# A change to a kernel

A Trainium2 kernel in Tile for eight cores. Each change is traced through the code before it is run; then its result is given, and at the end why.

## The inputs

From the reference program:

~~~python
D_MODEL = 1024
BATCH = 1
SEQ = 1024
DEPTH = 1
CHUNK = 64
HG_HEADS = 8
HG_DK = 64
HG_DV = 64
HG_WIDTH = HG_HEADS * HG_DK
CONV_WIDTH = 512
CONV_K = 3
N_BRANCH = 2
PEER_HEADS = 8
PEER_NKEYS = 128
PEER_N = PEER_NKEYS * PEER_NKEYS
PEER_QDIM = 256
PEER_HALF = PEER_QDIM // 2
PEER_TOPK = 16
PEER_BLOCK = 128
EPS = 1e-6
IN_SPLITS = [HG_WIDTH] * 4 + [CONV_WIDTH] * 3 + [N_BRANCH * D_MODEL]
IN_COLS = sum(IN_SPLITS)
kernel_name = "hybrid_hgrn2_shortconv_peer_block"
_drawn_inputs = setup_float32
def setup_float32(seed: int = 0) -> dict:
    key = jax.random.key(0)
    ks = jax.random.split(key, 18)
    f32 = jnp.float32
    nrm = lambda k, shape, scale: jax.random.normal(k, shape, f32) * scale
    gain = lambda k, shape: 1.0 + 0.02 * jax.random.normal(k, shape, f32)
    return {
        "x": jax.random.normal(ks[0], (BATCH, SEQ, D_MODEL), f32),
        "norm_mix_g": gain(ks[1], (DEPTH, D_MODEL)),
        "w_in": nrm(ks[2], (DEPTH, D_MODEL, IN_COLS), D_MODEL ** -0.5),
        "hg_lb_logits": nrm(ks[3], (DEPTH + 1, HG_WIDTH), 0.1),
        "hg_out_norm_g": gain(ks[4], (DEPTH, HG_WIDTH)),
        "conv_w": nrm(ks[5], (DEPTH, CONV_K, CONV_WIDTH), CONV_K ** -0.5),
        "w_branch_hg": nrm(ks[6], (DEPTH, HG_WIDTH, D_MODEL), HG_WIDTH ** -0.5),
        "w_branch_conv": nrm(ks[7], (DEPTH, CONV_WIDTH, D_MODEL), CONV_WIDTH ** -0.5),
        "w_out": nrm(ks[8], (DEPTH, D_MODEL, D_MODEL), D_MODEL ** -0.5),
        "norm_ffn_g": gain(ks[9], (DEPTH, D_MODEL)),
        "peer_w_query": nrm(ks[10], (DEPTH, D_MODEL, PEER_HEADS * PEER_QDIM), D_MODEL ** -0.5),
        "peer_keys1": nrm(ks[11], (DEPTH, PEER_HEADS, PEER_NKEYS, PEER_HALF), PEER_HALF ** -0.5),
        "peer_keys2": nrm(ks[12], (DEPTH, PEER_HEADS, PEER_NKEYS, PEER_HALF), PEER_HALF ** -0.5),
        "peer_u": nrm(ks[13], (DEPTH, PEER_N, D_MODEL), D_MODEL ** -0.5),
        "peer_v": nrm(ks[14], (DEPTH, PEER_N, D_MODEL), PEER_HEADS ** -0.5),
        "norm_final_g": gain(ks[15], (D_MODEL,)),
    }
def setup_float32(seed=0):
    import zlib
    import numpy as np
    out = dict(_drawn_inputs(seed))
    spreads = {}
    factors = {'hg_lb_logits': 4.449,
     'hg_out_norm_g': 11.979,
     'norm_final_g': 23.435,
     'norm_ffn_g': 10.985}
    for name, (base, spread) in spreads.items():
        noise = np.random.default_rng([zlib.crc32(name.encode()), seed]).standard_normal(out[name].shape)
        drawn = base * np.exp(spread * noise) if base else spread * noise
        out[name] = __import__('jax').numpy.asarray(drawn.astype(out[name].dtype))
    for name, factor in factors.items():
        out[name] = (out[name] * factor).astype(out[name].dtype)
    return out
def setup_inputs():
    return {k: jnp.asarray(v).astype(jnp.bfloat16) for k, v in setup_float32(0).items()}
~~~

## The kernel

This version passes the check below. Parts that the changes do not touch are left out, as marked.

~~~python
import contextlib
import numpy as np
import ml_dtypes
import concourse.bass as bass
from concourse import mybir
from concourse.kernels.custom_comms.mesh import (
    tile_mesh_allgather_device,
    tile_mesh_alltoall_device,
    tile_mesh_reducescatter_device,
)
F32 = mybir.dt.float32
F16 = mybir.dt.float16
BF = mybir.dt.bfloat16
I32 = mybir.dt.int32
AF = mybir.ActivationFunctionType
ALU = mybir.AluOpType
AX = mybir.AxisListType
ALL8 = ("core_a", "core_b", "hbm")
GROUPS = [list(range(8))]
EPS = 1e-6
TG = 16
def input_shard_spec():
    return {
        "x": (None, ALL8, None),
        "peer_u": (None, ALL8, None),
        "peer_v": (None, ALL8, None),
        "conv_w": (None, None, ALL8),
        "hg_lb_logits": (None, ALL8),
        "hg_out_norm_g": (None, ALL8),
    }
def kernel(tc, ins, outs):
# ... lines 32 to 39 left out
    masks = np.concatenate([np.tile(m_cross, (1, 4)), np.tile(m_diag, (1, 4))], axis=1).astype(np.uint16)
# ... lines 41 to 43 left out
    c_iotaE = nc.inline_tensor(np.tile(np.repeat(np.arange(128, dtype=np.float16), TG)[None], (128, 1)), name="c_iotaE")
    c_iota512 = nc.inline_tensor(np.tile(np.arange(128, dtype=np.int32)[None], (128, 4)), name="c_iota4")
    c_iotaA = nc.inline_tensor(np.tile(np.repeat(np.arange(16, dtype=np.float16), 16)[None], (128, 1)), name="c_iotaA")
    na = [16 // (a + 1) for a in range(16)]
    offs = np.concatenate([[0], np.cumsum(na)])
    NCAND = int(offs[-1])
    code = np.concatenate([[a * 16 + b for b in range(na[a])] for a in range(16)]).astype(np.int32)
    c_code = nc.inline_tensor(np.tile(code[None], (128, 8)), name="c_code")
# ... lines 52 to 54 left out
    c_blk = nc.inline_tensor(np.kron(np.eye(32), np.ones((4, 4))).astype(np.float32), name="c_blk")
    c_avg = nc.inline_tensor((np.kron(np.eye(2), np.ones((64, 64))) / 64).astype(ml_dtypes.bfloat16), name="c_avg")
    es = contextlib.ExitStack()
    with es:
        cst = es.enter_context(tc.sbuf_pool(name="cst", bufs=1))
        big = es.enter_context(tc.sbuf_pool(name="big", bufs=1))
        p1 = contextlib.ExitStack()
        w1 = p1.enter_context(tc.sbuf_pool(name="w1", bufs=1))
        hp = contextlib.ExitStack()
        H = hp.enter_context(tc.sbuf_pool(name="hg", bufs=1, side="right"))
        pps = contextlib.ExitStack()
        ps = pps.enter_context(tc.psum_pool(name="ps1", bufs=5))
        ptu_pool = pps.enter_context(tc.psum_pool(name="ptu1", bufs=2))
        pst = pps.enter_context(tc.psum_pool(name="pst1", bufs=1))
        win = ins["w_in"]
        x2 = big.tile([128, 1024], F32, name="x2")
        h2own = big.tile([128, 8, 128], F16, name="h2own")
        kT = big.tile([128, 16, 128], BF, name="kT")
        xo = w1.tile([128, 1024], BF, name="xo")
        nc.sync.dma_start(out=xo[:], in_=ins["x"][0, :, :])
        def load_const(src, shape, dt, pool=cst, eng=None):
            t = pool.tile(shape, dt, name=src.name + "_sb")
            (eng or nc.sync).dma_start(out=t[:], in_=src[:, :])
            return t
        nc.scalar.preload_act_table_set("sigmoid_and_others")
        rows = cst.tile([14, 128], BF, name="rows")
        nc.vector.memset(rows[:], 0.0)
        nc.scalar.dma_start(out=rows[0:8, :], in_=ins["norm_mix_g"][0, :].rearrange("(a p) -> a p", p=128))
        idf = load_const(c_idf, [128, 128], F16, eng=nc.scalar)
        idb = load_const(c_idb, [128, 128], BF)
        nc.sync.dma_start(out=rows[8:10, 0:64], in_=ins["hg_lb_logits"][:, :])
        nc.sync.dma_start(out=rows[10:11, 0:64], in_=ins["hg_out_norm_g"][:, :])
        nc.sync.dma_start(out=rows[11:14, 64:128], in_=ins["conv_w"][0, :, :])
        wc = w1.tile([128, 8, 448], BF, name="wc")
        for j, o in ((0, 512), (1, 3072), (6, 1024), (2, 0), (3, 2560), (4, 1536), (5, 2048)):
            nc.sync.dma_start(
                out=wc[:, :, j * 64:(j + 1) * 64],
                in_=win[0, :, bass.ds(pid * 64 + o, 64)].rearrange("(k p) n -> p k n", p=128),
            )
        mhalf = cst.tile([128, 1], F32, name="mhalf")
        nc.gpsimd.memset(mhalf[:], -0.5)
        def rsqrt(dst, src, eps, rr=slice(0, 128), eng=nc.gpsimd):
            eng.tensor_scalar(dst, src, eps, None, ALU.add)
            nc.gpsimd.tensor_tensor(dst, dst, mhalf[rr, :], ALU.pow)
        cols = cst.tile([128, 14], F32, name="cols")
        ss = cst.tile([128, 1], F32, name="ss")
        junk = w1.tile([128, 1024], BF, name="junk")
        nc.scalar.activation(junk[:], xo[:], AF.Square, scale=1.0 / 32, accum_out=ss[:])
        rsqrt(ss[:], ss[:], EPS)
        xn = w1.tile([128, 1024], F16, name="xn", tag="mg")
        nc.vector.tensor_scalar(xn[:], xo[:], ss[:], None, ALU.mult)
        pt = ptu_pool.tile([128, 16], BF, name="pt_rows", tag="tu")
        nc.tensor.transpose(pt[:, 0:14], rows[:], idb[0:14, 0:14])
        nc.vector.tensor_copy(cols[:], pt[:, 0:14])
        hTs = [big.tile([128, 8, 4, 128], F16, name="hT%d" % a, tag="hT%d" % a) for a in range(2)]
        hTo = w1.tile([128, 8, 128], F16, name="hTo")
        with tc.collective(replica_groups=GROUPS, shared_outs=[t[:] for t in hTs], sems=2) as cc:
            for a in range(2):
                pt = ptu_pool.tile([128, 4, 128], F16, name="pt_x", tag="tu")
                for k in range(4):
                    nc.tensor.transpose(pt[:, k, :], xn[:, (a * 4 + k) * 128:(a * 4 + k + 1) * 128], idf[:])
                hto_inst = nc.vector.tensor_mul(hTo[:, a * 4:a * 4 + 4, :], pt[:], cols[:, a * 4:a * 4 + 4].unsqueeze(2).to_broadcast([128, 4, 128]))
                cc.remote_dma_broadcast_einops(hTs[a][:].rearrange("p r k t -> p r (k t)"), hTo[:, a * 4:a * 4 + 4, :].rearrange("p k t -> p (k t)"),
                                               remote_sem=cc.sems[a], repeat="R p f -> S p R f")
            for a in range(2):
                cc.wait_inc(cc.sems[a], 16, acquire=[hTs[a][:]])
        hTk = lambda k, sl: hTs[k // 4][:, sl, k % 4, :]
        def after(inst, dep):
            tc.add_manual_dep(inst.ins, dep.ins.name, mybir.DependencyInfo(mybir.DependencyClass.Sync, mybir.DependencyReason.DATA),
                              reason="order")
        wg = big.tile([128, 8, 2048], BF, name="wg", tag="UT")
        rst_sb = load_const(c_rst, [128, 512], F32, H)
        avg = load_const(c_avg, [128, 128], BF, H)
        masks_sb = load_const(c_masks, [128, 1024], mybir.dt.uint16, H)
        for k in range(8):
            i_ = nc.sync.dma_start(out=wg[:, k, :], in_=win[0, k * 128:(k + 1) * 128, 3584:5632])
            after(i_, hto_inst)
        wab = w1.tile([128, 8, 1024], BF, name="wab")
        wo = w1.tile([128, 8, 1024], BF, name="wo")
        for q in range(4):
            rs_ = slice(q * 2, q * 2 + 2)
            nc.sync.dma_start(out=wab[0:64, rs_, :], in_=ins["w_branch_hg"][0].rearrange("(r p) n -> p r n", p=64)[:, rs_, :])
            nc.sync.dma_start(out=wab[64:128, rs_, :], in_=ins["w_branch_conv"][0].rearrange("(r p) n -> p r n", p=64)[:, rs_, :])
        for q in range(4):
            rs_ = slice(q * 2, q * 2 + 2)
            nc.sync.dma_start(out=wo[:, rs_, :], in_=ins["w_out"][0].rearrange("(k p) n -> p k n", p=128)[:, rs_, :])
        gff = w1.tile([128, 1024], BF, name="gff")
        gfin = cst.tile([128, 256], BF, name="gfin")
        gfi = ins["norm_final_g"][:]
        nc.sync.dma_start(out=gff[:], in_=ins["norm_ffn_g"][0, :].partition_broadcast(128))
        iota4 = load_const(c_iota512, [128, 512], I32)
        iotaA = load_const(c_iotaA, [128, 256], F16)
        codes = load_const(c_code, [128, 8 * NCAND], I32)
        iotaE = load_const(c_iotaE, [128, 128 * TG], F16)
        nc.sync.dma_start(out=gfin[:], in_=bass.AP(tensor=gfi.tensor, offset=gfi.offset, ap=[[0, 32], [256, 4], [1, 256]]))
        blk = load_const(c_blk, [128, 128], F32)
        lb = cst.tile([128, 4], F32, name="lb")
        nc.vector.tensor_sub(lb[0:64, 0:1], cols[0:64, 8:9], cols[0:64, 9:10])
        nc.scalar.activation(lb[0:64, 1:2], lb[0:64, 0:1], AF.Sigmoid)
        nc.scalar.activation(lb[0:64, 2:3], lb[0:64, 0:1], AF.Sigmoid, scale=-1.0)
        nc.vector.tensor_scalar(lb[0:64, 3:4], lb[0:64, 2:3], -1.0, None, ALU.mult)
        nc.vector.tensor_copy(lb[64:128, :], lb[0:64, :])
        gh = cst.tile([128, 1], F32, name="gh")
        nc.vector.tensor_scalar(gh[0:64, :], cols[0:64, 10:11], 0.5, None, ALU.mult)
        nc.vector.tensor_copy(gh[64:128, :], gh[0:64, :])
        qs = H.tile([128, 512], F32, name="qs")
        sg = H.tile([128, 512], F32, name="sg", tag="T1")
        tq = H.tile([128, 512], F32, name="tq", tag="T2")
        gc = H.tile([64, 1024], F32, name="gc")
        chs = H.tile([128, 1024], F16, name="chs")
        ccs = H.tile([128, 1024], F16, name="ccs")
        u = H.tile([128, 1026], F16, name="u")
        v = H.tile([128, 8, 64], F16, name="v")
        vm = H.tile([128, 8, 4, 64], F16, name="vm")
        PT = H.tile([128, 8, 128], F16, name="PT")
        Y = w1.tile([128, 8, 128], F16, name="Y", tag="Y")
        Yr = w1.tile([128, 8, 128], F16, name="Yr", tag="Yr")
        zer = cst.tile([128, 64], F16, name="zer")
        px = cst.tile([128, 17], F32, name="px")
        dw = cst.tile([128, 3, 64], F16, name="dw")
        nc.gpsimd.memset(u[64:128, 0:2], 0.0)
        nc.gpsimd.memset(vm[:], 0.0)
        nc.gpsimd.memset(PT[:], 0.0)
        epsb = cst.tile([128, 1], F32, name="epsb")
        nc.gpsimd.memset(epsb[:], EPS * 256.0)
        nc.gpsimd.memset(zer[:], 0.0)
        nc.gpsimd.memset(px[:, 0:1], 1.0)
        for j in range(3):
            nc.vector.tensor_scalar(dw[64:128, j, :], idf[64:128, 64:128], cols[64:128, 11 + j:12 + j], None, ALU.mult)
        def proj(c0, n, p=None, ks=range(8)):
            p = p or ps.tile([128, 512], F32, name="p_proj", tag="mm")
            for k in ks:
                nc.tensor.matmul(p[:], wc[:, k, c0:c0 + 128], hTk(k, slice(n * 4, (n + 1) * 4)), start=(k == 0), stop=(k == 7))
            return p
        pf = [proj(0, n, None, range(4)) for n in range(2)]
# ... lines 190 to 192 left out
        lf = H.tile([128, 512], F32, name="lf", tag="T0")
        kk = H.tile([128, 512], F32, name="kk")
        b = H.tile([128, 512], F32, name="b")
# ... lines 196 to 200 left out
        eb = H.tile([128, 512], F32, name="eb")
        d1 = H.tile([128, 512], F32, name="d1", tag="T3")
        d2 = H.tile([128, 512], F32, name="d2", tag="T4")
        d3 = H.tile([128, 512], F32, name="d3", tag="T1")
        e3 = H.tile([128, 512], F32, name="e3", tag="T5")
        qe = H.tile([128, 512], F16, name="qe")
        qf = H.tile([128, 512], F16, name="qf")
        kd = H.tile([128, 512], F16, name="kd")
        q1 = H.tile([128, 512], F16, name="q1")
        k1 = H.tile([128, 512], F16, name="k1")
        q2 = H.tile([128, 512], F32, name="q2", tag="T0")
        k2 = H.tile([128, 512], F32, name="k2", tag="T2")
        pv = ps.tile([128, 512], F32, name="p_v", tag="mm")
# ... lines 214 to 230 left out
        kdT = H.tile([128, 4, 2, 64], F16, name="kdT")
        ptk = pst.tile([128, 4, 128], F16, name="ptk", tag="tp")
# ... lines 233 to 235 left out
        for n in range(2):
            r0 = n * 64
            sl = slice(n * 512, (n + 1) * 512)
            pq = proj(128, n)
            nc.scalar.activation(tq[r0:r0 + 64, :], pq[0:64, :], AF.Tanh, scale=0.5)
            nc.vector.scalar_tensor_tensor(qs[r0:r0 + 64, :], tq[r0:r0 + 64, :], 1.0, pq[0:64, :], ALU.add, ALU.mult)
            nc.scalar.copy(ccs[64:128, sl], pq[64:128, :])
        nc.scalar.activation(eb[:], b[:], AF.Exp)
        nc.vector.tensor_mul(q2[:], qs[:], e3[:])
        nc.vector.tensor_mul(k2[:], kk[:], d3[:])
        dec = H.tile([128, 32, 16], F32, name="dec")
        ebl = eb[:].rearrange("p (c t) -> p c t", t=32)[:, :, 31]
        d2v = d2[:].rearrange("p (c t) -> p c t", t=32)
        bm = b32[:, :, 15:16].to_broadcast([128, 16, 16])
        nc.gpsimd.tensor_sub(d2v[:, :, 0:16], bm, b32[:, :, 0:16])
        nc.gpsimd.tensor_sub(d2v[:, :, 16:32], b32[:, :, 16:32], bm)
        nc.scalar.activation(d2[:], d2[:], AF.Exp)
        nc.gpsimd.tensor_copy(dec[:], ebl.unsqueeze(1).to_broadcast([128, 32, 16]))
        nc.gpsimd.memset(dec[:, :, 0:1], 0.0)
        nc.gpsimd.tensor_mul(k1[:], kk[:], d2[:])
        nc.gpsimd.tensor_mul(q1[:], qs[:], d2[:])
        S16 = H.tile([128, 64, 16], F16, name="S16")
        for eh in range(2):
            pu = ps.tile([128, 32, 16], F32, name="p_u", tag="mm")
            for h in range(2):
                for j in range(4):
                    nc.tensor.matmul(pu[h * 64:h * 64 + 64, :, 4 * j:4 * j + 4].rearrange("p e c -> p c e"), kdT[:, j, h, :],
                                     vm[:, h * 4 + j, :, eh * 32:(eh + 1) * 32], start=True, stop=True)
            nc.vector.tensor_tensor_scan(S16[:, eh * 32:(eh + 1) * 32, :].rearrange("p e c -> p (e c)"), dec[:].rearrange("p e c -> p (e c)"),
                                         pu[:].rearrange("p e c -> p (e c)"), 0.0, ALU.mult, ALU.add)
        nc.vector.tensor_mul(qe[:], qs[:], eb[:])
        nc.vector.tensor_tensor_scan(px[:, 1:17], ebl, zer[:, 0:16], 1.0, ALU.mult, ALU.add)
        nc.vector.tensor_mul(qf[64:128, :].rearrange("p (c t) -> p c t", t=32), qe[64:128, :].rearrange("p (c t) -> p c t", t=32),
                             px[64:128, 0:16].unsqueeze(2).to_broadcast([64, 16, 32]))
        Se = H.tile([128, 64], F16, name="Se")
        nc.vector.tensor_copy(Se[64:128, :], S16[0:64, :, 15])
        osq = H.tile([128, 512], BF, name="osq", tag="T4")
        mo = H.tile([128, 512], F32, name="mo", tag="T3")
        ro = H.tile([128, 512], F32, name="ro", tag="T5")
        pos = []
        for h in range(2):
            hb = h * 64
            pa = ps.tile([128, 512], F32, name="p_s1", tag="mm")
            pb = ps.tile([128, 512], F32, name="p_s2", tag="mm")
            for j in range(4):
                sl = slice(j * 128, (j + 1) * 128)
                nc.tensor.matmul(pb[:, sl], k2[hb:hb + 64, sl], q2[hb:hb + 64, sl], start=True, stop=True)
            for j in range(4):
                sl = slice(j * 128, (j + 1) * 128)
                nc.tensor.matmul(pa[:, sl], k1[hb:hb + 64, sl], q1[hb:hb + 64, sl], start=True, stop=True)
            PTh = PT[:, h * 4:(h + 1) * 4, :].rearrange("p a b -> p (a b)")
            nc.vector.copy_predicated(PTh, masks_sb[:, 512:1024], pb[:])
            nc.vector.copy_predicated(PTh, masks_sb[:, 0:512], pa[:])
            po = ps.tile([128, 512], F32, name="p_o", tag="mm")
            pos.append(po)
            oh = po[hb:hb + 64, :]
            nc.tensor.matmul(oh, Se[64:128, :] if h else zer[0:64, :], qf[64:128, :] if h else qe[0:64, :], start=True, stop=False, skip_group_check=True)
            for c in range(1, 16):
                cl = slice(c * 32, (c + 1) * 32)
                nc.tensor.matmul(oh[:, cl], S16[hb:hb + 64, :, c - 1], qe[hb:hb + 64, cl], start=False, stop=False, skip_group_check=True)
            for j in range(4):
                nc.tensor.matmul(oh[:, j * 128:(j + 1) * 128], v[:, h * 4 + j, :], PT[:, h * 4 + j, :], start=False, stop=True, skip_group_check=True)
        pgs = []
        for n in range(2):
            sl = slice(n * 512, (n + 1) * 512)
            pg = proj(256, n)
            pgs.append(pg)
            nc.scalar.activation(gc[:, sl], pg[0:64, :], AF.Tanh, scale=0.5)
            nc.vector.scalar_tensor_tensor(gc[:, sl], gc[:, sl], 1.0, pg[0:64, :], ALU.add, ALU.mult)
        for h in range(2):
            hb = h * 64
            hs = slice(hb, hb + 64)
            sl = slice(h * 512, (h + 1) * 512)
            nc.scalar.activation(osq[hs, :], pos[h][hs, :], AF.Square)
            nc.vector.scalar_tensor_tensor(mo[hs, :], pos[h][hs, :], gh[hs, :], gc[:, sl], ALU.mult, ALU.mult)
        pss = ps.tile([128, 512], F32, name="p_ss", tag="mm")
        nc.tensor.matmul(pss[:], avg[:], osq[:], start=True, stop=True)
        with tc.manual_schedule(engines={mybir.EngineType.Activation}):
            nc.scalar.preload_act_table_set("natural_log_exp_and_others")
            nc.scalar.activation(ro[:], pss[:], AF.Ln, bias=epsb[:])
            nc.scalar.activation(ro[:], ro[:], AF.Exp, scale=-0.5)
        for h in range(2):
            hs = slice(h * 64, h * 64 + 64)
            nc.vector.tensor_mul(Y[0:64, h * 4:(h + 1) * 4, :].rearrange("p a b -> p (a b)"), mo[hs, :], ro[hs, :])
        gts = w1.tile([128, 2048], F16, name="gts")
        for g in range(4):
            p = ps.tile([128, 512], F32, name="p_g", tag="mm")
            for k in range(8):
                nc.tensor.matmul(p[:], hTo[:, k, :], wg[:, k, g * 512:(g + 1) * 512], start=(k == 0), stop=(k == 7))
            nc.scalar.activation(gts[:, g * 512:(g + 1) * 512], p[:], AF.Tanh, scale=0.5)
        for n in range(2):
            sl = slice(n * 512, (n + 1) * 512)
            nc.gpsimd.tensor_mul(u[64:128, 2 + n * 512:2 + (n + 1) * 512], chs[64:128, sl], ccs[64:128, sl])
            pc_ = ps.tile([128, 512], F32, name="p_cv", tag="mm")
            for d in range(3):
                nc.tensor.matmul(pc_[64:128, :], dw[64:128, d, :], u[64:128, d + n * 512:d + (n + 1) * 512], start=(d == 0), stop=(d == 2))
            cv = H.tile([128, 512], F32, name="cv", bufs=2)
            nc.scalar.copy(cv[64:128, :], pc_[64:128, :])
            nc.vector.tensor_mul(Y[64:128, n * 4:(n + 1) * 4, :].rearrange("p a b -> p (a b)"), cv[64:128, :], pgs[n][64:128, :])
        tile_mesh_alltoall_device(tc, Yr[:], Y[:], replica_groups=GROUPS)
        hp.close()
        mg = w1.tile([128, 1024], F16, name="mg", tag="mg")
        mgT = w1.tile([128, 8, 128], F16, name="mgT", tag="Y")
        for n in range(2):
            sl = slice(n * 512, (n + 1) * 512)
            pa = ps.tile([128, 512], F32, name="p_ma", tag="mm")
            pb = ps.tile([128, 512], F32, name="p_mb", tag="mm")
            for r in range(8):
                ma_inst = nc.tensor.matmul(pa[:], Yr[0:64, r, :], wab[0:64, r, sl], start=(r == 0), stop=(r == 7))
                nc.tensor.matmul(pb[:], Yr[64:128, r, :], wab[64:128, r, sl], start=(r == 0), stop=(r == 7))
            t1 = w1.tile([128, 512], F32, name="m1", bufs=2)
            t2 = w1.tile([128, 512], F32, name="m2", bufs=2)
            nc.vector.scalar_tensor_tensor(t1[:], gts[:, n * 512:(n + 1) * 512], 1.0, pa[:], ALU.add, ALU.mult)
            nc.vector.scalar_tensor_tensor(t2[:], gts[:, 1024 + n * 512:1024 + (n + 1) * 512], 1.0, pb[:], ALU.add, ALU.mult)
            nc.vector.tensor_add(mg[:, sl], t1[:], t2[:])
            ptm = pst.tile([128, 4, 128], F16, name="ptm", tag="tp")
            for k in range(4):
                nc.tensor.transpose(ptm[:, k, :], mg[:, n * 512 + k * 128:n * 512 + (k + 1) * 128], idf[:])
            nc.scalar.copy(mgT[:, n * 4:(n + 1) * 4, :], ptm[:])
        xss = cst.tile([128, 2], F32, name="xss")
        pxs = [ps.tile([128, 512], F32, name="p_x%d" % n, tag="mm") for n in range(2)]
        for a in range(2):
            for n in range(2):
                for k in range(a * 4, a * 4 + 4):
                    nc.tensor.matmul(pxs[n][:], mgT[:, k, :], wo[:, k, n * 512:(n + 1) * 512], start=(k == 0), stop=(k == 7))
        for n in range(2):
            sl = slice(n * 512, (n + 1) * 512)
            nc.vector.scalar_tensor_tensor(x2[:, sl], pxs[n][:], 0.5, xo[:, sl], ALU.mult, ALU.add)
            nc.scalar.activation(junk[:, sl], x2[:, sl], AF.Square, scale=1.0 / 32, accum_out=xss[:, n:n + 1])
        nc.vector.tensor_add(xss[:, 0:1], xss[:, 0:1], xss[:, 1:2])
        rsqrt(xss[:, 0:1], xss[:, 0:1], EPS)
        h2 = w1.tile([128, 1024], F16, name="h2", tag="Yr")
        h2Ts = [big.tile([128, 8, 4, 128], F16, name="h2T%d" % a, tag="hT%d" % a) for a in range(2)]
        with tc.collective(replica_groups=GROUPS, shared_outs=[t[:] for t in h2Ts], sems=2) as cc:
            for n in range(2):
                sl = slice(n * 512, (n + 1) * 512)
                nc.vector.scalar_tensor_tensor(h2[:, sl], x2[:, sl], xss[:, 0:1], gff[:, sl], ALU.mult, ALU.mult)
                pth = pst.tile([128, 4, 128], F16, name="pth", tag="tp")
                for k in range(4):
                    nc.tensor.transpose(pth[:, k, :], h2[:, n * 512 + k * 128:n * 512 + (k + 1) * 128], idf[:])
                nc.scalar.copy(h2own[:, n * 4:(n + 1) * 4, :], pth[:])
                cc.remote_dma_broadcast_einops(h2Ts[n][:].rearrange("p r k t -> p r (k t)"), h2own[:, n * 4:(n + 1) * 4, :].rearrange("p k t -> p (k t)"),
                                               remote_sem=cc.sems[n], repeat="R p f -> S p R f")
            for n in range(2):
                cc.wait_inc(cc.sems[n], 16, acquire=[h2Ts[n][:]])
        UT = big.tile([128, 8, 2048], BF, name="UT", tag="UT")
        for g in range(2):
            kst = w1.tile([128, 8, 128], BF, name="kst", tag="us", bufs=4)
            nc.sync.dma_start(out=kst[:], in_=ins["peer_keys%d" % (g + 1)][0].rearrange("h n c -> n h c"))
            ptk2 = ptu_pool.tile([128, 8, 128], BF, name="ptk2", tag="tu")
            for k in range(8):
                nc.tensor.transpose(ptk2[:, k, :], kst[:, k, :], idb[:])
            nc.scalar.copy(kT[:, g * 8:(g + 1) * 8, :], ptk2[:])
        for i in range(16):
            us = w1.tile([128, 1024], BF, name="us", tag="us", bufs=4)
            nc.sync.dma_start(out=us[:], in_=ins["peer_u"][0, i * 128:(i + 1) * 128, :])
            ptu = ptu_pool.tile([128, 8, 128], BF, name="ptu", tag="tu")
            for k in range(8):
                nc.tensor.transpose(ptu[:, k, :], us[:, k * 128:(k + 1) * 128], idb[:])
            (nc.vector.tensor_copy if i % 3 == 0 else nc.scalar.copy)(UT[:, :, i * 128:(i + 1) * 128], ptu[:])
        wqs = es.enter_context(tc.sbuf_pool(name="wqs", bufs=1, side="right", reuse_waits="tile"))
        WV = wqs.tile([128, 8, 2048], BF, name="WV", tag="WV")
        for g in range(4):
            for a in range(2):
                i_ = nc.sync.dma_start(out=WV[:, a * 4:a * 4 + 4, g * 512:(g + 1) * 512],
                                       in_=ins["peer_w_query"][0].rearrange("(k p) n -> p k n", p=128)[:, a * 4:a * 4 + 4, g * 512:(g + 1) * 512])
                after(i_, ma_inst)
        p1.close()
        pps.close()
        w2 = es.enter_context(tc.sbuf_pool(name="w2", bufs=1, reuse_waits="tile"))
        ps2 = es.enter_context(tc.psum_pool(name="ps2", bufs=5, reuse_waits="tile"))
        act = w2.tile([128, 16, 8, 128], F16, name="act")
        qT = w2.tile([128, 16, 128], F16, name="qT", tag="qT")
        sp = w2.tile([128, 2048], I32, name="sp", tag="Gs", bufs=2)
        v12 = w2.tile([128, 16, 16], F32, name="v12")
        with tc.high_priority(offset=260):
            for g in range(4):
                p = ps2.tile([128, 512], F32, name="p_q", tag="u")
                for j in range(4):
                    m = g * 4 + j
                    for k in range(8):
                        nc.tensor.matmul(p[:, j * 128:(j + 1) * 128], WV[:, k, m * 128:(m + 1) * 128], h2own[:, k, :], start=(k == 0), stop=(k == 7))
                nc.scalar.copy(qT[:, g * 4:(g + 1) * 4, :], p[:].rearrange("p (a b) -> p a b", b=128))
                p = ps2.tile([128, 512], F32, name="p_s", tag="u")
                for j in range(4):
                    m = g * 4 + j
                    nc.tensor.matmul(p[:, j * 128:(j + 1) * 128], qT[:, m, :], kT[:, (m % 2) * 8 + m // 2, :], start=True, stop=True)
                nc.vector.scalar_tensor_tensor(sp[:, g * 512:(g + 1) * 512], p[:].bitcast(I32), -128, iota4[:], ALU.bitwise_and, ALU.bitwise_or)
            spf = sp[:].bitcast(F32)
            for m in range(16):
                sm = spf[:, m * 128:(m + 1) * 128]
                rep = w2.tile([128, 128], F32, name="rep", bufs=3)
# ... lines 428 to 430 left out
        V = wqs.tile([128, 16, 1024], BF, name="V", tag="WV")
        for q in range(8):
            nc.sync.dma_start(out=V[:, q * 2:q * 2 + 2, :], in_=ins["peer_v"][0].rearrange("(i p) d -> p i d", p=128)[:, q * 2:q * 2 + 2, :])
        i12 = w2.tile([128, 256], I32, name="i12")
        nc.vector.tensor_scalar(i12[:], v12[:].rearrange("p a b -> p (a b)").bitcast(I32), 127, None, ALU.bitwise_and)
        i12f = w2.tile([128, 16, 16], F16, name="i12f")
        nc.vector.tensor_copy(i12f[:].rearrange("p a b -> p (a b)"), i12[:])
        iE = w2.tile([128, 16, 16, 16], F16, name="iE", tag="OO", bufs=2)
        nc.scalar.copy(iE[:], i12f[:].unsqueeze(3).to_broadcast([128, 16, 16, 16]))
        vv = v12[:].rearrange("p (h s) k -> p h s k", s=2)
        cand = w2.tile([128, 8, NCAND], F32, name="cand")
# ... lines 442 to 447 left out
        ts = w2.tile([128, 8, 16], F32, name="ts")
        for h in range(8):
            rep2 = w2.tile([128, NCAND], F32, name="rep2", bufs=3)
# ... lines 451 to 453 left out
        ci = w2.tile([128, 8, 2, 16], I32, name="ci")
# ... lines 455 to 457 left out
        cf = w2.tile([128, 16, 16], F16, name="cf")
        nc.vector.tensor_copy(cf[:].rearrange("p a k -> p (a k)"), ci[:].rearrange("p h s k -> p (h s k)"))
        eq = w2.tile([128, 16, 16, 16], F16, name="eq", tag="OO", bufs=2)
# ... lines 461 to 464 left out
        ge = w2.tile([128, 8, 16], F32, name="ge")
# ... lines 466 to 469 left out
        trio = w2.tile([128, 3, 128], F16, name="trio")
# ... lines 471 to 473 left out
        gz = cst.tile([128, 8], F32, name="gz")
# ... lines 475 to 477 left out
        ptr = ps2.tile([128, 3, 128], F16, name="ptr", tag="g", bufs=3)
        for s in range(3):
            nc.tensor.transpose(ptr[:, s, :], trio[:, s, :], idf[:])
        trT = w2.tile([128, 3, 128], F16, name="trT")
# ... lines 482 to 484 left out
        for pc in range(4):
            Gs = w2.tile([128, 128, 32], F16, name="Gs", tag="Gs", bufs=2)
            for tg in range(32 // TG):
                OO = w2.tile([128, 2, 128, TG], F16, name="OO", tag="OO", bufs=2)
# ... lines 489 to 494 left out
                for t4 in range(TG // 4):
                    p = ps2.tile([128, 512], F32, name="p_G", tag="g", bufs=3)
# ... lines 497 to 500 left out
            Gr = w2.tile([128, 8, 16, 32], F16, name="Gr", bufs=3)
# ... lines 502 to 504 left out
        for q in range(2):
            for i in range(16):
                p = ps2.tile([128, 512], F32, name="p_u2", tag="u")
# ... lines 508 to 512 left out
        x2r = w2.tile([128, 4, 256], F32, name="x2r", tag="qT")
        for g in range(4):
            nc.sync.dma_start(out=x2r[:, g, :], in_=x2[g * 32:(g + 1) * 32, :].rearrange("p (c e) -> p c e", c=4))
        fr = w2.tile([128, 4, 256], BF, name="fr")
        fin = x2r
        fa = big.tile([128, 4, 8, 256], BF, name="fa", tag="UT")
        fss = cst.tile([128, 4], F32, name="fss")
        out_v = out[0].rearrange("t d -> (t d)").rearrange("(r q e) -> q r e", r=8, e=256)
        def finals(Rg, g, r0, r1):
            rr = slice(r0, r1)
            pr = ps2.tile([128, 256], F32, name="p_r", tag="g", bufs=3)
# ... lines 524 to 527 left out
            pm = ps2.tile([128, 1], F32, name="p_m", tag="g", bufs=3)
# ... lines 529 to 534 left out
        for vt in range(8):
# ... lines 536 to 539 left out
            Pp = w2.tile([128, 4, 256], BF, name="Pp", tag="Gs", bufs=2)
            pp = [ps2.tile([128, 512], F32, name="p_v%d" % d, tag="u") for d in range(2)]
# ... lines 542 to 547 left out
            if v2 == 0:
                Rg = w2.tile([128, 8, 256], BF, name="Rg", tag="OO", bufs=2)
# ... lines 550 to 562 left out
~~~

## The check

Each version is built for the chip and then run in the instruction-level simulator with its race detector on. The run must end, and the outputs must be finite and agree with the reference within bounds. A version can fail by a data race, a semaphore race, a deadlock, NaN or inf, wrong values, a read of memory that it has not written, or a refusal by the build. The simulator fills memory that was never written with NaN and refuses most reads of bytes that still belong to an earlier tile. Tile gives a tile its slot at its first write; tiles of one tag take their slots in the order in which the code first writes them, while other ready work may be reordered; a deadlock over slots is found when the kernel is built.

## Change 1, to the kernel above

~~~diff
--- before.py
+++ after.py
@@ -122,32 +122,27 @@
         def after(inst, dep):
             tc.add_manual_dep(inst.ins, dep.ins.name, mybir.DependencyInfo(mybir.DependencyClass.Sync, mybir.DependencyReason.DATA),
                               reason="order")
-        wg = big.tile([128, 8, 2048], BF, name="wg", tag="UT")
         rst_sb = load_const(c_rst, [128, 512], F32, H)
         avg = load_const(c_avg, [128, 128], BF, H)
         masks_sb = load_const(c_masks, [128, 1024], mybir.dt.uint16, H)
-        for k in range(8):
-            i_ = nc.sync.dma_start(out=wg[:, k, :], in_=win[0, k * 128:(k + 1) * 128, 3584:5632])
-            after(i_, hto_inst)
         wab = w1.tile([128, 8, 1024], BF, name="wab")
         wo = w1.tile([128, 8, 1024], BF, name="wo")
+        wgs = []
+        def load_gate(g):
+            wg = w1.tile([128, 8, 512], BF, name="wg", bufs=2)
+            for a in range(2):
+                i_ = nc.sync.dma_start(out=wg[:, a * 4:a * 4 + 4, :],
+                                       in_=win[0, :, 3584 + g * 512:4096 + g * 512].rearrange("(k p) n -> p k n", p=128)[:, a * 4:a * 4 + 4, :])
+                after(i_, hto_inst)
+            wgs.append(wg)
+        load_gate(0)
+        load_gate(1)
         for q in range(4):
             rs_ = slice(q * 2, q * 2 + 2)
-            nc.sync.dma_start(out=wab[0:64, rs_, :], in_=ins["w_branch_hg"][0].rearrange("(r p) n -> p r n", p=64)[:, rs_, :])
-            nc.sync.dma_start(out=wab[64:128, rs_, :], in_=ins["w_branch_conv"][0].rearrange("(r p) n -> p r n", p=64)[:, rs_, :])
-        for q in range(4):
-            rs_ = slice(q * 2, q * 2 + 2)
-            nc.sync.dma_start(out=wo[:, rs_, :], in_=ins["w_out"][0].rearrange("(k p) n -> p k n", p=128)[:, rs_, :])
-        gff = w1.tile([128, 1024], BF, name="gff")
-        gfin = cst.tile([128, 256], BF, name="gfin")
-        gfi = ins["norm_final_g"][:]
-        nc.sync.dma_start(out=gff[:], in_=ins["norm_ffn_g"][0, :].partition_broadcast(128))
-        iota4 = load_const(c_iota512, [128, 512], I32)
-        iotaA = load_const(c_iotaA, [128, 256], F16)
-        codes = load_const(c_code, [128, 8 * NCAND], I32)
-        iotaE = load_const(c_iotaE, [128, 128 * TG], F16)
-        nc.sync.dma_start(out=gfin[:], in_=bass.AP(tensor=gfi.tensor, offset=gfi.offset, ap=[[0, 32], [256, 4], [1, 256]]))
-        blk = load_const(c_blk, [128, 128], F32)
+            i_ = nc.sync.dma_start(out=wab[0:64, rs_, :], in_=ins["w_branch_hg"][0].rearrange("(r p) n -> p r n", p=64)[:, rs_, :])
+            after(i_, hto_inst)
+            i_ = nc.sync.dma_start(out=wab[64:128, rs_, :], in_=ins["w_branch_conv"][0].rearrange("(r p) n -> p r n", p=64)[:, rs_, :])
+            after(i_, hto_inst)
         lb = cst.tile([128, 4], F32, name="lb")
         nc.vector.tensor_sub(lb[0:64, 0:1], cols[0:64, 8:9], cols[0:64, 9:10])
         nc.scalar.activation(lb[0:64, 1:2], lb[0:64, 0:1], AF.Sigmoid)
@@ -272,85 +267,92 @@
         osq = H.tile([128, 512], BF, name="osq", tag="T4")
         mo = H.tile([128, 512], F32, name="mo", tag="T3")
         ro = H.tile([128, 512], F32, name="ro", tag="T5")
-        pos = []
-        for h in range(2):
-            hb = h * 64
-            pa = ps.tile([128, 512], F32, name="p_s1", tag="mm")
-            pb = ps.tile([128, 512], F32, name="p_s2", tag="mm")
-            for j in range(4):
-                sl = slice(j * 128, (j + 1) * 128)
-                nc.tensor.matmul(pb[:, sl], k2[hb:hb + 64, sl], q2[hb:hb + 64, sl], start=True, stop=True)
-            for j in range(4):
-                sl = slice(j * 128, (j + 1) * 128)
-                nc.tensor.matmul(pa[:, sl], k1[hb:hb + 64, sl], q1[hb:hb + 64, sl], start=True, stop=True)
-            PTh = PT[:, h * 4:(h + 1) * 4, :].rearrange("p a b -> p (a b)")
-            nc.vector.copy_predicated(PTh, masks_sb[:, 512:1024], pb[:])
-            nc.vector.copy_predicated(PTh, masks_sb[:, 0:512], pa[:])
-            po = ps.tile([128, 512], F32, name="p_o", tag="mm")
-            pos.append(po)
-            oh = po[hb:hb + 64, :]
-            nc.tensor.matmul(oh, Se[64:128, :] if h else zer[0:64, :], qf[64:128, :] if h else qe[0:64, :], start=True, stop=False, skip_group_check=True)
-            for c in range(1, 16):
-                cl = slice(c * 32, (c + 1) * 32)
-                nc.tensor.matmul(oh[:, cl], S16[hb:hb + 64, :, c - 1], qe[hb:hb + 64, cl], start=False, stop=False, skip_group_check=True)
-            for j in range(4):
-                nc.tensor.matmul(oh[:, j * 128:(j + 1) * 128], v[:, h * 4 + j, :], PT[:, h * 4 + j, :], start=False, stop=True, skip_group_check=True)
-        pgs = []
+        cbs = H.tile([128, 1024], F16, name="cbs")
         for n in range(2):
             sl = slice(n * 512, (n + 1) * 512)
-            pg = proj(256, n)
-            pgs.append(pg)
+            pg = proj(256, n, ptu_pool.tile([128, 512], F32, name="p_pg", tag="tu"))
             nc.scalar.activation(gc[:, sl], pg[0:64, :], AF.Tanh, scale=0.5)
             nc.vector.scalar_tensor_tensor(gc[:, sl], gc[:, sl], 1.0, pg[0:64, :], ALU.add, ALU.mult)
-        for h in range(2):
-            hb = h * 64
-            hs = slice(hb, hb + 64)
-            sl = slice(h * 512, (h + 1) * 512)
-            nc.scalar.activation(osq[hs, :], pos[h][hs, :], AF.Square)
-            nc.vector.scalar_tensor_tensor(mo[hs, :], pos[h][hs, :], gh[hs, :], gc[:, sl], ALU.mult, ALU.mult)
-        pss = ps.tile([128, 512], F32, name="p_ss", tag="mm")
-        nc.tensor.matmul(pss[:], avg[:], osq[:], start=True, stop=True)
-        with tc.manual_schedule(engines={mybir.EngineType.Activation}):
-            nc.scalar.preload_act_table_set("natural_log_exp_and_others")
-            nc.scalar.activation(ro[:], pss[:], AF.Ln, bias=epsb[:])
-            nc.scalar.activation(ro[:], ro[:], AF.Exp, scale=-0.5)
-        for h in range(2):
-            hs = slice(h * 64, h * 64 + 64)
-            nc.vector.tensor_mul(Y[0:64, h * 4:(h + 1) * 4, :].rearrange("p a b -> p (a b)"), mo[hs, :], ro[hs, :])
+            nc.scalar.copy(cbs[64:128, sl], pg[64:128, :])
         gts = w1.tile([128, 2048], F16, name="gts")
         for g in range(4):
-            p = ps.tile([128, 512], F32, name="p_g", tag="mm")
+            p = ptu_pool.tile([128, 512], F32, name="p_g", tag="tu")
             for k in range(8):
-                nc.tensor.matmul(p[:], hTo[:, k, :], wg[:, k, g * 512:(g + 1) * 512], start=(k == 0), stop=(k == 7))
+                nc.tensor.matmul(p[:], hTo[:, k, :], wgs[g][:, k, :], start=(k == 0), stop=(k == 7))
             nc.scalar.activation(gts[:, g * 512:(g + 1) * 512], p[:], AF.Tanh, scale=0.5)
+            if g < 2:
+                load_gate(g + 2)
         for n in range(2):
             sl = slice(n * 512, (n + 1) * 512)
             nc.gpsimd.tensor_mul(u[64:128, 2 + n * 512:2 + (n + 1) * 512], chs[64:128, sl], ccs[64:128, sl])
-            pc_ = ps.tile([128, 512], F32, name="p_cv", tag="mm")
+            pc_ = ptu_pool.tile([128, 512], F32, name="p_cv", tag="tu")
             for d in range(3):
                 nc.tensor.matmul(pc_[64:128, :], dw[64:128, d, :], u[64:128, d + n * 512:d + (n + 1) * 512], start=(d == 0), stop=(d == 2))
-            cv = H.tile([128, 512], F32, name="cv", bufs=2)
-            nc.scalar.copy(cv[64:128, :], pc_[64:128, :])
-            nc.vector.tensor_mul(Y[64:128, n * 4:(n + 1) * 4, :].rearrange("p a b -> p (a b)"), cv[64:128, :], pgs[n][64:128, :])
+            nc.vector.tensor_mul(Y[64:128, n * 4:(n + 1) * 4, :].rearrange("p a b -> p (a b)"), pc_[64:128, :], cbs[64:128, sl])
+        with tc.high_priority(offset=80):
+            for h in range(2):
+                hb = h * 64
+                pb = ps.tile([128, 512], F32, name="p_s2", tag="mm")
+                for j in range(4):
+                    sl = slice(j * 128, (j + 1) * 128)
+                    nc.tensor.matmul(pb[:, sl], k2[hb:hb + 64, sl], q2[hb:hb + 64, sl], start=True, stop=True)
+                pa = ps.tile([128, 512], F32, name="p_s1", tag="mm")
+                for j in range(4):
+                    sl = slice(j * 128, (j + 1) * 128)
+                    nc.tensor.matmul(pa[:, sl], k1[hb:hb + 64, sl], q1[hb:hb + 64, sl], start=True, stop=True)
+                PTh = PT[:, h * 4:(h + 1) * 4, :].rearrange("p a b -> p (a b)")
+                nc.vector.copy_predicated(PTh, masks_sb[:, 512:1024], pb[:])
+                nc.vector.copy_predicated(PTh, masks_sb[:, 0:512], pa[:])
+            pos = []
+            for h in range(2):
+                hb = h * 64
+                po = ps.tile([128, 512], F32, name="p_o", tag="mm")
+                pos.append(po)
+                oh = po[hb:hb + 64, :]
+                nc.tensor.matmul(oh, Se[64:128, :] if h else zer[0:64, :], qf[64:128, :] if h else qe[0:64, :], start=True, stop=False, skip_group_check=True)
+                for c in range(1, 16):
+                    cl = slice(c * 32, (c + 1) * 32)
+                    nc.tensor.matmul(oh[:, cl], S16[hb:hb + 64, :, c - 1], qe[hb:hb + 64, cl], start=False, stop=False, skip_group_check=True)
+                for j in range(4):
+                    nc.tensor.matmul(oh[:, j * 128:(j + 1) * 128], v[:, h * 4 + j, :], PT[:, h * 4 + j, :], start=False, stop=True, skip_group_check=True)
+            for h in range(2):
+                hs = slice(h * 64, h * 64 + 64)
+                nc.scalar.activation(osq[hs, :], pos[h][hs, :], AF.Square)
+                nc.vector.scalar_tensor_tensor(mo[hs, :], pos[h][hs, :], gh[hs, :], gc[:, h * 512:(h + 1) * 512], ALU.mult, ALU.mult)
+            pss = ps.tile([128, 512], F32, name="p_ss", tag="mm")
+            nc.tensor.matmul(pss[:], avg[:], osq[:], start=True, stop=True)
+            with tc.manual_schedule(engines={mybir.EngineType.Activation}):
+                nc.scalar.preload_act_table_set("natural_log_exp_and_others")
+                nc.scalar.activation(ro[:], pss[:], AF.Ln, bias=epsb[:])
+                nc.scalar.activation(ro[:], ro[:], AF.Exp, scale=-0.5)
+            for h in range(2):
+                hs = slice(h * 64, h * 64 + 64)
+                nc.vector.tensor_mul(Y[0:64, h * 4:(h + 1) * 4, :].rearrange("p a b -> p (a b)"), mo[hs, :], ro[hs, :])
+        for q in range(4):
+            rs_ = slice(q * 2, q * 2 + 2)
+            nc.sync.dma_start(out=wo[:, rs_, :], in_=ins["w_out"][0].rearrange("(k p) n -> p k n", p=128)[:, rs_, :])
+        gff = w1.tile([128, 1024], BF, name="gff")
+        nc.sync.dma_start(out=gff[:], in_=ins["norm_ffn_g"][0, :].partition_broadcast(128))
         tile_mesh_alltoall_device(tc, Yr[:], Y[:], replica_groups=GROUPS)
         hp.close()
-        mg = w1.tile([128, 1024], F16, name="mg", tag="mg")
+        ma_first = None
         mgT = w1.tile([128, 8, 128], F16, name="mgT", tag="Y")
         for n in range(2):
             sl = slice(n * 512, (n + 1) * 512)
             pa = ps.tile([128, 512], F32, name="p_ma", tag="mm")
             pb = ps.tile([128, 512], F32, name="p_mb", tag="mm")
             for r in range(8):
-                ma_inst = nc.tensor.matmul(pa[:], Yr[0:64, r, :], wab[0:64, r, sl], start=(r == 0), stop=(r == 7))
+                mi_ = nc.tensor.matmul(pa[:], Yr[0:64, r, :], wab[0:64, r, sl], start=(r == 0), stop=(r == 7))
+                ma_first = ma_first or mi_
                 nc.tensor.matmul(pb[:], Yr[64:128, r, :], wab[64:128, r, sl], start=(r == 0), stop=(r == 7))
-            t1 = w1.tile([128, 512], F32, name="m1", bufs=2)
-            t2 = w1.tile([128, 512], F32, name="m2", bufs=2)
+            t1 = w1.tile([128, 512], F16, name="m1", bufs=2)
+            t2 = w1.tile([128, 512], F16, name="m2", bufs=2)
             nc.vector.scalar_tensor_tensor(t1[:], gts[:, n * 512:(n + 1) * 512], 1.0, pa[:], ALU.add, ALU.mult)
             nc.vector.scalar_tensor_tensor(t2[:], gts[:, 1024 + n * 512:1024 + (n + 1) * 512], 1.0, pb[:], ALU.add, ALU.mult)
-            nc.vector.tensor_add(mg[:, sl], t1[:], t2[:])
-            ptm = pst.tile([128, 4, 128], F16, name="ptm", tag="tp")
+            ptm = pst.tile([128, 4, 128], F32, name="ptm", tag="tp")
             for k in range(4):
-                nc.tensor.transpose(ptm[:, k, :], mg[:, n * 512 + k * 128:n * 512 + (k + 1) * 128], idf[:])
+                nc.tensor.matmul(ptm[:, k, :], t1[:, k * 128:(k + 1) * 128], idf[:], start=True, stop=False)
+                nc.tensor.matmul(ptm[:, k, :], t2[:, k * 128:(k + 1) * 128], idf[:], start=False, stop=True)
             nc.scalar.copy(mgT[:, n * 4:(n + 1) * 4, :], ptm[:])
         xss = cst.tile([128, 2], F32, name="xss")
         pxs = [ps.tile([128, 512], F32, name="p_x%d" % n, tag="mm") for n in range(2)]
@@ -362,8 +364,8 @@
             sl = slice(n * 512, (n + 1) * 512)
             nc.vector.scalar_tensor_tensor(x2[:, sl], pxs[n][:], 0.5, xo[:, sl], ALU.mult, ALU.add)
             nc.scalar.activation(junk[:, sl], x2[:, sl], AF.Square, scale=1.0 / 32, accum_out=xss[:, n:n + 1])
-        nc.vector.tensor_add(xss[:, 0:1], xss[:, 0:1], xss[:, 1:2])
-        rsqrt(xss[:, 0:1], xss[:, 0:1], EPS)
+        nc.vector.scalar_tensor_tensor(xss[:, 0:1], xss[:, 0:1], EPS, xss[:, 1:2], ALU.add, ALU.add)
+        nc.gpsimd.tensor_tensor(xss[:, 0:1], xss[:, 0:1], mhalf[:], ALU.pow)
         h2 = w1.tile([128, 1024], F16, name="h2", tag="Yr")
         h2Ts = [big.tile([128, 8, 4, 128], F16, name="h2T%d" % a, tag="hT%d" % a) for a in range(2)]
         with tc.collective(replica_groups=GROUPS, shared_outs=[t[:] for t in h2Ts], sems=2) as cc:
@@ -389,17 +391,26 @@
         for i in range(16):
             us = w1.tile([128, 1024], BF, name="us", tag="us", bufs=4)
             nc.sync.dma_start(out=us[:], in_=ins["peer_u"][0, i * 128:(i + 1) * 128, :])
-            ptu = ptu_pool.tile([128, 8, 128], BF, name="ptu", tag="tu")
-            for k in range(8):
-                nc.tensor.transpose(ptu[:, k, :], us[:, k * 128:(k + 1) * 128], idb[:])
+            with tc.issue_after(ma_first.ins) if i >= 8 else contextlib.nullcontext():
+                ptu = ptu_pool.tile([128, 8, 128], BF, name="ptu", tag="tu")
+                for k in range(8):
+                    nc.tensor.transpose(ptu[:, k, :], us[:, k * 128:(k + 1) * 128], idb[:])
             (nc.vector.tensor_copy if i % 3 == 0 else nc.scalar.copy)(UT[:, :, i * 128:(i + 1) * 128], ptu[:])
+        gfin = cst.tile([128, 256], BF, name="gfin")
+        gfi = ins["norm_final_g"][:]
+        iota4 = load_const(c_iota512, [128, 512], I32)
+        iotaA = load_const(c_iotaA, [128, 256], F16)
+        codes = load_const(c_code, [128, 8 * NCAND], I32)
+        iotaE = load_const(c_iotaE, [128, 128 * TG], F16)
+        nc.sync.dma_start(out=gfin[:], in_=bass.AP(tensor=gfi.tensor, offset=gfi.offset, ap=[[0, 32], [256, 4], [1, 256]]))
+        blk = load_const(c_blk, [128, 128], F32)
         wqs = es.enter_context(tc.sbuf_pool(name="wqs", bufs=1, side="right", reuse_waits="tile"))
         WV = wqs.tile([128, 8, 2048], BF, name="WV", tag="WV")
         for g in range(4):
             for a in range(2):
                 i_ = nc.sync.dma_start(out=WV[:, a * 4:a * 4 + 4, g * 512:(g + 1) * 512],
                                        in_=ins["peer_w_query"][0].rearrange("(k p) n -> p k n", p=128)[:, a * 4:a * 4 + 4, g * 512:(g + 1) * 512])
-                after(i_, ma_inst)
+                after(i_, ma_first)
         p1.close()
         pps.close()
         w2 = es.enter_context(tc.sbuf_pool(name="w2", bufs=1, reuse_waits="tile"))
~~~

### Trace

**Step 1. Hunks in order.**
- Hunk 1: `wg` leaves `big` tag "UT" and becomes four [128,8,512] BF tiles in `w1`, tag wg, `bufs=2`, through `load_gate`. `wab` gains `after(i_, hto_inst)`. The `wo`, `gff`, `gfin`, iota, codes and `blk` loads move later.
- Hunk 2: new `cbs` in H. `p_pg`, `p_g` and `p_cv` go to PSUM tag "tu" (2 banks). `cv` is gone. The score block moves after the convolution, under `tc.high_priority(offset=80)`. `wo` and `gff` load before the all-to-all.
- Hunk 2, later: `mg` is gone, `t1`/`t2` become F16, and `ptm` becomes F32 and is filled by accumulating matmuls. `ma_first` replaces `ma_inst`.
- Hunk 3: `EPS` is folded into the add on `xss`, followed by a direct pow.
- Hunk 4: `tc.issue_after(ma_first.ins)` for i >= 8, the constant loads, and `after(i_, ma_first)`.

**Step 2. Gate slots.** The first calls give wgs[0] in slot 0 and wgs[1] in slot 1. At g=0 the matmuls read wgs[0], then `load_gate(2)` takes slot 0 after those reads. At g=1 wgs[3] takes slot 1. At g=2 and g=3 nothing is loaded, and wgs[2] and wgs[3] exist. Source columns for g=3 are 5120:5632, the old end; each half is [128,4,512] on both sides. Could the sync queue close a circle? `load_gate(2)` waits for the g=0 matmuls, which need `hTo` and wgs[0], both with earlier producers. No circle.

**Step 3. Tag "tu".** Each [128,512] F32 tile is 2 KiB, one bank; 5+2+1 is still 8. First-write order: pt_rows, pt_x twice, p_pg0, p_pg1, p_g0..3, p_cv0, p_cv1, ptk2 twice, ptu. p_g0 needs p_pg0 released, that is its Tanh, its `scalar_tensor_tensor` and `nc.scalar.copy(cbs[64:128, sl], pg[64:128, :])`. None of these waits for a later "tu" tile. p_cv0 follows p_g2 in its slot and needs `u`, made from `chs` and `ccs`, which precede. ptk2 follows the convolution multiply. Acyclic.

**Step 4. Convolution operands.** `tensor_mul(Y[64:128...], pc_[64:128, :], cbs[64:128, sl])` has one PSUM input and one SBUF input, both 64x512. The page on PSUM allows VectorE at most one PSUM tensor input, so this is legal. `cbs[64:128, sl]` is written by the copy for the same n before it is read; partitions 0 to 63 are never read.

**Step 5. Tag "mm" in the moved block.** Order: p_s2, p_s1 (h=0), p_s2, p_s1 (h=1), p_o twice, p_ss. Five slots: the fifth is p_o0; p_o1 takes p_s2 of h=0 after its `copy_predicated`; p_ss takes the next. The `PT` predicated copies do not need `po`. `mo` needs `gc`, whose producers sit on "tu" and do not wait for this block. High priority cannot push a tile past an earlier "mm" tile, since `pu` is written first in code order. `p_s2` still lands in `PT` before `p_s1`. It closes.

**Step 6. Transpose by matmul.** Stationary t1[:,128 columns], moving `idf` F16 gives t1.T, and t2.T is added. ptm is 4x128 F32 = 2 KiB, the bank exactly. Does `start=True` for k=1 damage k=0? It clears the bank's bits, not data, so group k=0 is harmed only if its second matmul comes after it. `t1` is ready before `t2`, so k=1's first matmul could look ready early. The same-bank TensorE writes inside one tile are kept in queue order, so the sequence is k0/t1, k0/t2, k1/t1, k1/t2. The bits of k=0 are then no longer needed. In range, F16 rounding of two terms instead of their sum is of the same order as the old F16 `mg`. `pst` holds this in its one bank after `ptk`, and the n=1 tile waits for the `mgT` copy.

**Step 7. Norm.** (xss0 + EPS) + xss1, then pow with `mhalf` (-0.5), is the same value as before. Both columns are written by `accum_out`, and GpSimd touches only SBUF.

**Step 8. Space.** The peak is cst, big, w1 and H together.
- big: 4096+2048+4096+8192+8192+32768 = 59392.
- cst: 768 (rows, idf, idb) + 512+2048+512+1600+4096+512 + 128+96+384 + small tiles at 32 or 64, 320 in all = 10976. (NCAND = 50, so codes are 1600.)
- w1: nine 2048 entries (xo, junk, mg, hTo, gff, Y, Yr, m1, m2) = 18432; wc 7168; wab, wo, wg 49152; gts 4096; us 8192; total 87040.
- H: eighteen 2048 entries = 36864; gc and vm 8192; avg 256, u 2080, v 1024, five F16 tiles 5120, kdT 1024, Se 128; total 54688.

The sum is 212096. The Trainium skill's SBUF page gives 224 KiB less 16 KiB scratch, about 208 KiB. About 700 bytes remain. Lines 190 to 235 are partly left out; every tile used later is declared in print, and the verdict rests on those.

**Step 9. Moved constants.** `iota4` is first read in the `sp` step, `codes` and `iotaA` after that, and `gfin` and `blk` toward `finals` (partly left out); all loads precede in code. `gff` is loaded before the h2 multiply and `wo` before `pxs`. The pool `cst` is still open.

**Step 10. UT and issue_after.** `UT` no longer shares with `wg`, so its slot is free and early transposes are legal. For i=0..7 there is no added edge; for i=8..15 transposes queue behind `ma_first`. us tile 12 reuses a slot freed by tile 8, so its DMA waits for `ma_first`. `ma_first` needs `wab` and `Yr`; `wab` was issued long before, and the all-to-all needs `Y`, which no `us` tile feeds. "tu" order agrees with code order. `ma_first or mi_` keeps the r=0, n=0 matmul.

**Step 11. WV over H.** `after(i_, ma_first)` is earlier than before. Do H readers finish? `ma_first` reads `Yr`, filled only after `Y` is complete, and `Y`'s last products come from `mo`, `ro` and `cbs`. The pool also has `reuse_waits="tile"`, which waits for the old tiles. left use is 157408, and `WV` takes 32768 on the right side, clear of w1.

**Step 12. Weighing.** No fault was met. The tightest place is SBUF, about 700 bytes under the limit. The riskiest new access is the paired accumulation in `ptm`, closed by the queue order of TensorE writes to one tile and by `start=False, stop=True` directly after each start. The forecast is that the version passes, with a build refusal for space as the likeliest alternative.

Verdict before the run: it passes the check (chance of passing: 80 in 100).

### Result

The version passed the check.

## Why change 1 passed

A near version read memory that it had not written, or went out of bounds:

~~~text
concourse.bass_interp.WorkerFailure: Worker process crashed during simulation: 1 (exit code 1), 2 (exit code 1), 3 (exit code 1), 4 (exit code 1), 5 (exit code 1), 6 (exit code 1), 7 (exit code 1), 8 (exit code 1)
Worker 1 raised RuntimeError: Attempt to read data for sbuf tensor gc_215 (id: 34) accessed memory that's uninitialized
(The other workers' errors are in this exception's `raised`, and on stderr.)
~~~

From that version to this one:

~~~diff
--- before.py
+++ after.py
@@ -268,42 +268,4 @@
         mo = H.tile([128, 512], F32, name="mo", tag="T3")
         ro = H.tile([128, 512], F32, name="ro", tag="T5")
-        for h in range(2):
-            hb = h * 64
-            pb = ps.tile([128, 512], F32, name="p_s2", tag="mm")
-            for j in range(4):
-                sl = slice(j * 128, (j + 1) * 128)
-                nc.tensor.matmul(pb[:, sl], k2[hb:hb + 64, sl], q2[hb:hb + 64, sl], start=True, stop=True)
-            pa = ps.tile([128, 512], F32, name="p_s1", tag="mm")
-            for j in range(4):
-                sl = slice(j * 128, (j + 1) * 128)
-                nc.tensor.matmul(pa[:, sl], k1[hb:hb + 64, sl], q1[hb:hb + 64, sl], start=True, stop=True)
-            PTh = PT[:, h * 4:(h + 1) * 4, :].rearrange("p a b -> p (a b)")
-            nc.vector.copy_predicated(PTh, masks_sb[:, 512:1024], pb[:])
-            nc.vector.copy_predicated(PTh, masks_sb[:, 0:512], pa[:])
-        pos = []
-        for h in range(2):
-            hb = h * 64
-            po = ps.tile([128, 512], F32, name="p_o", tag="mm")
-            pos.append(po)
-            oh = po[hb:hb + 64, :]
-            nc.tensor.matmul(oh, Se[64:128, :] if h else zer[0:64, :], qf[64:128, :] if h else qe[0:64, :], start=True, stop=False, skip_group_check=True)
-            for c in range(1, 16):
-                cl = slice(c * 32, (c + 1) * 32)
-                nc.tensor.matmul(oh[:, cl], S16[hb:hb + 64, :, c - 1], qe[hb:hb + 64, cl], start=False, stop=False, skip_group_check=True)
-            for j in range(4):
-                nc.tensor.matmul(oh[:, j * 128:(j + 1) * 128], v[:, h * 4 + j, :], PT[:, h * 4 + j, :], start=False, stop=True, skip_group_check=True)
-        for h in range(2):
-            hs = slice(h * 64, h * 64 + 64)
-            nc.scalar.activation(osq[hs, :], pos[h][hs, :], AF.Square)
-            nc.vector.scalar_tensor_tensor(mo[hs, :], pos[h][hs, :], gh[hs, :], gc[:, h * 512:(h + 1) * 512], ALU.mult, ALU.mult)
-        pss = ps.tile([128, 512], F32, name="p_ss", tag="mm")
-        nc.tensor.matmul(pss[:], avg[:], osq[:], start=True, stop=True)
-        with tc.manual_schedule(engines={mybir.EngineType.Activation}):
-            nc.scalar.preload_act_table_set("natural_log_exp_and_others")
-            nc.scalar.activation(ro[:], pss[:], AF.Ln, bias=epsb[:])
-            nc.scalar.activation(ro[:], ro[:], AF.Exp, scale=-0.5)
-        for h in range(2):
-            hs = slice(h * 64, h * 64 + 64)
-            nc.vector.tensor_mul(Y[0:64, h * 4:(h + 1) * 4, :].rearrange("p a b -> p (a b)"), mo[hs, :], ro[hs, :])
         cbs = H.tile([128, 1024], F16, name="cbs")
         for n in range(2):
@@ -328,4 +290,43 @@
                 nc.tensor.matmul(pc_[64:128, :], dw[64:128, d, :], u[64:128, d + n * 512:d + (n + 1) * 512], start=(d == 0), stop=(d == 2))
             nc.vector.tensor_mul(Y[64:128, n * 4:(n + 1) * 4, :].rearrange("p a b -> p (a b)"), pc_[64:128, :], cbs[64:128, sl])
+        with tc.high_priority(offset=80):
+            for h in range(2):
+                hb = h * 64
+                pb = ps.tile([128, 512], F32, name="p_s2", tag="mm")
+                for j in range(4):
+                    sl = slice(j * 128, (j + 1) * 128)
+                    nc.tensor.matmul(pb[:, sl], k2[hb:hb + 64, sl], q2[hb:hb + 64, sl], start=True, stop=True)
+                pa = ps.tile([128, 512], F32, name="p_s1", tag="mm")
+                for j in range(4):
+                    sl = slice(j * 128, (j + 1) * 128)
+                    nc.tensor.matmul(pa[:, sl], k1[hb:hb + 64, sl], q1[hb:hb + 64, sl], start=True, stop=True)
+                PTh = PT[:, h * 4:(h + 1) * 4, :].rearrange("p a b -> p (a b)")
+                nc.vector.copy_predicated(PTh, masks_sb[:, 512:1024], pb[:])
+                nc.vector.copy_predicated(PTh, masks_sb[:, 0:512], pa[:])
+            pos = []
+            for h in range(2):
+                hb = h * 64
+                po = ps.tile([128, 512], F32, name="p_o", tag="mm")
+                pos.append(po)
+                oh = po[hb:hb + 64, :]
+                nc.tensor.matmul(oh, Se[64:128, :] if h else zer[0:64, :], qf[64:128, :] if h else qe[0:64, :], start=True, stop=False, skip_group_check=True)
+                for c in range(1, 16):
+                    cl = slice(c * 32, (c + 1) * 32)
+                    nc.tensor.matmul(oh[:, cl], S16[hb:hb + 64, :, c - 1], qe[hb:hb + 64, cl], start=False, stop=False, skip_group_check=True)
+                for j in range(4):
+                    nc.tensor.matmul(oh[:, j * 128:(j + 1) * 128], v[:, h * 4 + j, :], PT[:, h * 4 + j, :], start=False, stop=True, skip_group_check=True)
+            for h in range(2):
+                hs = slice(h * 64, h * 64 + 64)
+                nc.scalar.activation(osq[hs, :], pos[h][hs, :], AF.Square)
+                nc.vector.scalar_tensor_tensor(mo[hs, :], pos[h][hs, :], gh[hs, :], gc[:, h * 512:(h + 1) * 512], ALU.mult, ALU.mult)
+            pss = ps.tile([128, 512], F32, name="p_ss", tag="mm")
+            nc.tensor.matmul(pss[:], avg[:], osq[:], start=True, stop=True)
+            with tc.manual_schedule(engines={mybir.EngineType.Activation}):
+                nc.scalar.preload_act_table_set("natural_log_exp_and_others")
+                nc.scalar.activation(ro[:], pss[:], AF.Ln, bias=epsb[:])
+                nc.scalar.activation(ro[:], ro[:], AF.Exp, scale=-0.5)
+            for h in range(2):
+                hs = slice(h * 64, h * 64 + 64)
+                nc.vector.tensor_mul(Y[0:64, h * 4:(h + 1) * 4, :].rearrange("p a b -> p (a b)"), mo[hs, :], ro[hs, :])
         for q in range(4):
             rs_ = slice(q * 2, q * 2 + 2)
~~~

The easiest break was `gc`. The moved block reads it in `nc.vector.scalar_tensor_tensor(mo[hs, :], pos[h][hs, :], gh[hs, :], gc[:, h * 512:(h + 1) * 512], ALU.mult, ALU.mult)`. Its only printed writers are `nc.scalar.activation(gc[:, sl], pg[0:64, :], AF.Tanh, scale=0.5)` and the multiply after it.

The rule comes from the code and the message: dependencies follow the order in which the code writes the accesses, so a read waits only for writers already written above it. The near version put the whole score block, `mo` included, above the `proj(256, n, ...)` loop. The read then had no producer, and the later Tanh could only be made to wait for it. The run stopped on `gc_215` "accessed memory that's uninitialized"; the message names the tensor but not the reader. The printed code leaves the `mo` multiply, the block's only read of `gc`: the other printed read, the multiply in the `proj(256, n, ...)` loop, follows the Tanh that writes the same columns.

The passing version writes the block after the convolution, so both `gc` halves precede the read in code. `tc.high_priority(offset=80)` changes preference among ready work and does not remove that dependency. In the kernel before the change, the scores also came first, but the `mo` loop stood after the `pgs` loop, and that protected it.

The trace in hindsight. Step 5 came nearest the decisive point: "`mo` needs `gc`, whose producers sit on "tu"". It tested that for a circle of waits only, and never said that the producers stand earlier in code, which is what the near version lacked. Step 8 recounts to 59392 + 10976 + 87040 + 54688 = 212096 bytes, about 700 below the limit, but rested on left-out lines adding no tile. Step 11 rested on a guess at what `reuse_waits="tile"` does. The result settles the space doubt, the "tu" and "mm" slot order and the paired accumulation in `ptm` for the simulator; a chip run is not run.

To carry over. When a block is moved ahead of or behind other code, list every tile it reads and check that each writer stands above the new place in code order; a priority setting does not supply a missing writer.
